# A change to a kernel

A Trainium2 kernel in Tile for eight cores. Each change is traced through the code before it is run; then its result is given, and at the end why.

## The inputs

From the reference program:

~~~python
D_MODEL = 1024
BATCH = 1
SEQ = 1024
DEPTH = 2
DEC_BATCH = 1
DEC_SEQ = 512
PAST_LEN = 128
N_META = 16
HEAD_DIM = 64
BLOCK = 128
WINDOW = 128
ROPE_THETA = 10000.0
EPS = 1e-6
NEG_INF = -1e30
A_WIDTH = D_MODEL // 2
A_HEADS = A_WIDTH // HEAD_DIM
A_KV_HEADS = A_HEADS // 4
A_GROUP = A_HEADS // A_KV_HEADS
B_WIDTH = D_MODEL - A_WIDTH
B_VDIM = 2 * HEAD_DIM
B_HEADS = B_WIDTH // B_VDIM
MIX_WIDTH = A_WIDTH + B_WIDTH
A_Q = A_HEADS * HEAD_DIM
A_KV = A_KV_HEADS * HEAD_DIM
B_QK = 2 * B_HEADS * HEAD_DIM
IN_SIZES = (A_Q, A_KV, A_KV, A_WIDTH, B_QK, B_QK, B_WIDTH, B_WIDTH)
IN_WIDTH = A_Q + 2 * A_KV + A_WIDTH + 2 * B_QK + 2 * B_WIDTH
kernel_name = 'hymba_style_window_gqa_diff_attn_encoder'
_drawn_inputs = setup_float32
def setup_float32(seed: int = 0) -> dict:
    key = jax.random.key(0)
    ks = jax.random.split(key, 14)
    f32 = jnp.float32
    return {
        'x_prompt': jax.random.normal(ks[0], (BATCH, SEQ, D_MODEL), f32),
        'x_sample': jax.random.normal(ks[1], (DEC_BATCH, DEC_SEQ, D_MODEL), f32),
        'meta_tokens': jax.random.normal(ks[2], (N_META, D_MODEL), f32),
        'w_in': jax.random.normal(ks[3], (DEPTH, D_MODEL, IN_WIDTH), f32) * D_MODEL ** -0.5,
        'w_out': jax.random.normal(ks[4], (DEPTH, MIX_WIDTH, D_MODEL), f32) * MIX_WIDTH ** -0.5,
        'pre_norm_g': 1.0 + 0.02 * jax.random.normal(ks[5], (DEPTH, D_MODEL), f32),
        'post_norm_g': 1.0 + 0.02 * jax.random.normal(ks[6], (DEPTH, D_MODEL), f32),
        'sink_logits': 0.5 * jax.random.normal(ks[7], (DEPTH, A_HEADS), f32),
        'lambda_q1': 0.1 * jax.random.normal(ks[8], (DEPTH, HEAD_DIM), f32),
        'lambda_k1': 0.1 * jax.random.normal(ks[9], (DEPTH, HEAD_DIM), f32),
        'lambda_q2': 0.1 * jax.random.normal(ks[10], (DEPTH, HEAD_DIM), f32),
        'lambda_k2': 0.1 * jax.random.normal(ks[11], (DEPTH, HEAD_DIM), f32),
        'subln_g': 1.0 + 0.02 * jax.random.normal(ks[12], (DEPTH, B_VDIM), f32),
    }
def setup_float32(seed=0):
    import zlib
    import numpy as np
    out = dict(_drawn_inputs(seed))
    spreads = {}
    factors = {}
    for name, (base, spread) in spreads.items():
        noise = np.random.default_rng([zlib.crc32(name.encode()), seed]).standard_normal(out[name].shape)
        drawn = base * np.exp(spread * noise) if base else spread * noise
        out[name] = __import__('jax').numpy.asarray(drawn.astype(out[name].dtype))
    for name, factor in factors.items():
        out[name] = (out[name] * factor).astype(out[name].dtype)
    return out
def setup_inputs():
    return {k: jnp.asarray(v).astype(jnp.bfloat16) for k, v in setup_float32(0).items()}
~~~

## The kernel

This version passes the check below. Parts that the changes do not touch are left out, as marked.

~~~python
import math
from contextlib import ExitStack
import numpy as np
import ml_dtypes
import concourse.bass as bass
from concourse import mybir
from concourse.libnrt import PhysicalAddress, get_dma_mask_from_physical, logical_to_physical_core_id
F32 = mybir.dt.float32
BF = mybir.dt.bfloat16
ALU = mybir.AluOpType
ACTF = mybir.ActivationFunctionType
AX = mybir.AxisListType
# ... lines 13 to 63 left out
def emit(tc, ins, outs, tabs, safe, flag):
    tab_d, cst_d, mm_d = tabs
    nc = tc.nc
    V, A, P, G = nc.vector, nc.scalar, nc.tensor, nc.gpsimd
# ... lines 68 to 70 left out
    def after(d, trig):
        tc.add_manual_dep(
            d.ins, trig.ins.name,
            mybir.DependencyInfo(mybir.DependencyClass.Sync, mybir.DependencyReason.DATA),
            reason="dma order")
    with tc.sbuf_pool(name="const", bufs=1) as cp, \
# ... lines 77 to 84 left out
        def misc(name, dt=F32):
            return pp.tile([128, 512 if dt == F32 else 1024], dt, name=name, tag="misc", bufs=1)
        A.preload_act_table_set(LOADSETS)
        with tc.manual_schedule():
            ends = {}
            def open_gather():
                ends["P"] = wp.tile([128, 8, 1024], BF, name="ea", tag="w_aq")
                ends["S"] = wp.tile([64, 8, 1024], BF, name="eb", tag="w_ag") if safe else wp.tile([128, 4, 1024], BF, name="eb", tag="w_bk")
                shared = [ends["P"][:], ends["S"][:]] + ([] if safe else [oka[:]])
                return stack.enter_context(tc.collective(replica_groups=GROUPS, shared_outs=shared, sems=4))
            def gather(cc, i, src, dst, stores, whole=None):
                if whole is None:
                    whole = stores[0][1]
                def store():
                    for o, t, trig in stores:
                        d = nc.sync.dma_start(out=o, in_=t)
                        if trig is not None:
                            after(d, trig)
# ... lines 103 to 175 left out
            w_specs = {"kv": (512, 256), "bk": (1792, 512), "bv": (2304, 512), "aq": (0, 512), "bq": (1280, 512),
                       "ag": (768, 512), "bg": (2816, 512)}
            W = {}
            def load_w(l, nm):
                off, n = w_specs[nm]
                if nm in ("aq", "ag"):
                    W[nm[1], l] = wp.tile([128, 8, 1024], BF, name=f"w_{nm}{l}", tag=f"w_{nm}")
                if nm[1] in "qg":
                    lo = 512 * (nm[0] == "b")
                    t = W[nm[1], l][:, :, lo:lo + 512]
                else:
                    t = wp.tile([128, 8, n], BF, name=f"w_{nm}{l}", tag=f"w_{nm}")
                src = w_in[l].rearrange("(k p) c -> p k c", p=128)
                W[nm, l] = t
                return [nc.sync.dma_start(out=t[:, :, :], in_=src[:, :, off:off + n])]
# ... lines 191 to 195 left out
            for nm in ("kv", "bk", "aq", "bv", "bq"):
                load_w(0, nm)
# ... lines 198 to 206 left out
                nc.gpsimd.dma_start(out=mmask[:].rearrange("p s f -> p (s f)"), in_=mm_d[:, :])
                sinkf = cp.tile([128, 2], F32, name="sinkf")
                sink8 = cp.tile([128, 2], F32, name="sink8")
                V.tensor_copy(sinkf[:], sinkt[:])
                V.tensor_scalar(sink8[:], sinkf[:], 8.0, None, ALU.mult)
            pgb = cp.tile([128, 1024], BF, name="pgb")
            nc.gpsimd.dma_start(out=pgb[:], in_=ins["post_norm_g"][1].partition_broadcast(128))
            epst = cp.tile([128, 2], F32, name="epst")
            V.memset(epst[:, 0:1], EPS)
            V.memset(epst[:, 1:2], 1.0)
            vm = cp.tile([128, 2], F32, name="vm")
            V.tensor_copy(vm[:], cst[:, 768:770])
            vec = cp.tile([128, 34], F32, name="vec")
            vecb = cp.tile([128, 34], BF, name="vecb")
            def vectors(r0, r1):
                pv = misc(f"pvec{r0}", BF)
                n = r1 - r0
                P.transpose(pv[:, 0:n], (vrow2 if r0 else vrow)[:], ident[0:n, 0:n])
                V.tensor_copy(vec[:, r0:r1], pv[:, 0:r1 - r0])
                if r0 == 0:
                    V.tensor_copy(vecb[:, r0:r1], vec[:, r0:r1])
            vectors(0, 16)
            def pre_g(l, c):
                return vec[:, 8 * l + c:8 * l + c + 1]
            def post_g(l, c):
                return vec[:, 16 + 8 * l + c:16 + 8 * l + c + 1]
            VBs = ap.tile([128, 6, 129], BF, name="VBs")
            VAs = ap.tile([128, 6, 65], BF, name="VAs")
            RL = ap.tile([128, 2, 32], F32, name="RL")
            sndv = ap.tile([128, 8, 194], BF, name="sndvP")
            PQ = ap.tile([128, 400], BF, name="PQ")
            G.memset(RL[:], 1.0)
            for s in "SP":
                G.memset(Q["A", s][64:128, :, :], 0.0)
                G.memset(Q["B", s][0:64, :, :], 0.0)
            G.memset(sndv[:, :, 128:129], 1.0)
            G.memset(sndv[:, :, 193:194], 1.0)
            G.memset(VBs[:, 0:4, 128:129], 1.0)
            G.memset(VAs[:, 0:4, 64:65], 1.0)
            G.memset(PQ[:, 288:400], 0.0)
            PAs = {s: ap.tile([128, FS[s] // 16 if s == "P" else 4, 3, 128], BF, name=f"PA{s}") for s in "PS"}
            V.tensor_copy(VBs[:, 4:6, 128], vm[:])
            V.tensor_copy(VAs[:, 4:6, 64], vm[:])
            xT, hT, sq = {}, {}, {}
            def newT(d, nm, s, l, bufs=2):
                d[s] = dp.tile([128, 8, FS[s]], BF, name=f"{nm}{s}{l}", tag=f"{nm}{s}", bufs=bufs)
                return d[s]
            for s, x, n in (("S", xb, 68), ("P", xa, 128)):
                F = FS[s]
                newT(xT, "xT", s, 0), newT(hT, "hT", s, 0), newT(sq, "sq", s, 0, 1)
                pt = acc(f"ptx{s}", BF)
                ptv = pt[:, 0:8 * F].rearrange("p (c t) -> p c t", t=F)
                for c in range(8):
                    P.transpose(ptv[:, c, :], x[0:n, 128 * c:128 * c + 128], ident[0:n, 0:n])
                g_b = vec[:, 0:8].unsqueeze(2).to_broadcast([128, 8, F])
                A.activation(sq[s][:], ptv, ACTF.Square)
                V.tensor_tensor(hT[s][:], ptv, g_b, ALU.mult)
                V.tensor_copy(xT[s][:], ptv)
            def rsqrt(out, in_, n, nparts=128, tmp=None):
                t = out if tmp is None else tmp
                A.activation(t, in_, ACTF.Ln, bias=epst[0:nparts, 0:1], scale=1.0 / n)
                return A.activation(out, t, ACTF.Exp, scale=-0.5)
            sublns = cp.tile([128, 2], F32, name="sublns")
            lam_init = [0.8 - 0.6 * math.exp(-0.3 * l) for l in range(2)]
            nlam = cp.tile([128, 2], F32, name="nlam")
            es = cp.tile([128, 2], F32, name="es")
            mulB = cp.tile([128, 2], F32, name="mulB")
            def small_vectors():
                vectors(16, 34)
                for l in range(2):
                    V.tensor_scalar(sublns[:, l:l + 1], vec[:, 32 + l:33 + l], 1.0 - lam_init[l], None, ALU.mult)
                lprod = cp.tile([128, 2, 2, 64], F32, name="lprod")
                V.tensor_tensor(lprod[:].rearrange("p a l d -> p a (l d)"), lamv[:, 0::2, :], lamv[:, 1::2, :], ALU.mult)
                lsum = cp.tile([128, 2, 2], F32, name="lsum")
                V.tensor_reduce(lsum[:].rearrange("p a l -> p (a l)"), lprod[:].rearrange("p a l d -> p (a l) d"), AX.X, ALU.add)
                A.activation(lsum[:], lsum[:], ACTF.Exp)
                V.tensor_tensor(nlam[:], lsum[:, 1, :], lsum[:, 0, :], ALU.subtract)
                for l in range(2):
                    V.tensor_scalar(nlam[:, l:l + 1], nlam[:, l:l + 1], -lam_init[l], -1.0, ALU.add, ALU.add)
                V.tensor_scalar(mulB[:], nlam[:], tab[:, 0, T:T + 1], 1.0, ALU.mult, ALU.add)
# ... lines 287 to 293 stand in the diff
                    for c in range(8):
                        P.matmul(pss[:, 0:F], ones, sq[s][:, c, :], start=(c == 0), stop=(c == 7))
                    if s == "P":
                        for c in range(8):
                            P.matmul(pss[:, F:F + 1], sq[s][:, c, :], ones[:, 0:1], start=(c == 0), stop=(c == 7))
                    n = F + (s == "P")
                    r = dp.tile([128, n], F32, name=f"rstd{s}{l}", tag=f"rstd{s}", bufs=1)
                    rsqrt(r[:], pss[:, 0:n], 1024)
                    rstd[s] = r[:, 0:F]
                    rtk[s] = r[:, F:n]
                    c2 = dp.tile([128, 2, F], BF, name=f"cs{s}{l}", tag=f"cs{s}", bufs=1)
                    V.tensor_tensor(c2[:], tab[:, :, T0[s]:T0[s] + F], rstd[s].unsqueeze(1).to_broadcast([128, 2, F]), ALU.mult)
                    cs[s] = c2
                def proj(out, w, n, s):
                    F = FS[s]
                    for k in range(8):
                        for i in range(n):
                            P.matmul(out[:, i * F:(i + 1) * F], w[:, k, 128 * i:128 * i + 128], hT[s][:, k, :],
                                         start=(k == 0 and i == 0), stop=(k == 7), skip_group_check=True)
                    return out[:, 0:n * F].rearrange("p (i t) -> p i t", t=F)
                def rope(src, n, outf, s, name):
                    F = FS[s]
                    raw = dp.tile([128, 4, F], BF, name=name + "raw", tag="raw" + s, bufs=3 if s == "S" else 2)
                    A.activation(raw[:, 0:src.shape[1], :], src, ACTF.Copy)
                    def fin():
                        t1 = dp.tile([128, 4, F], BF, name=name + "t1", tag="t1" + s)
                        t2 = dp.tile([128, 4, F], BF, name=name + "t2", tag="t2" + s)
                        pr = acc(f"{name}rot")
                        prv = pr[:, 0:n * F].rearrange("p (b t) -> p b t", t=F)
                        P.matmul(prv, rot, raw[:, 0:n, :], start=True, stop=True)
                        V.tensor_tensor(t1[:, 0:n, :], raw[:, 0:n, :], cs[s][:, 0, :].unsqueeze(1).to_broadcast([128, n, F]), ALU.mult)
                        V.tensor_tensor(t2[:, 0:n, :], prv, cs[s][:, 1, :].unsqueeze(1).to_broadcast([128, n, F]), ALU.mult)
                        return outf(t1, t2, raw)
                    return fin
                (sndk, sndq, K, ra, rb, sbv, sav, rbv, rav, rvP), cc = opened.pop() if opened else open_collective(l)
                if True:
                    nsem = [0]
                    def a2a(dst, src, pat="R p S f -> S p R f"):
                        sem = cc.sems[nsem[0]]
                        nsem[0] += 1
                        inc = cc.remote_dma_broadcast_einops(dst, src, remote_sem=sem, rearrange=pat)
                        cc.wait_inc(sem, inc, acquire=[dst])
                        return cc.last_trigger
                    done = {}
                    def stage_kv(s):
                        t = proj(big(f"pkv{s}{l}")[:, 0, :], W["kv", l], 2 if s == "S" else 1, s)
                        F = FS[s]
                        def out_ak(t1, t2, raw):
                            akc = dp.tile([128, F], BF, name=f"akc{s}{l}", tag=f"akc{s}", bufs=1)
                            V.tensor_tensor(akc[:], t1[:, 0, :], t2[:, 0, :], ALU.add)
                            V.tensor_copy(sndk[s][0:64, 0:4, :], akc[0:64, :].unsqueeze(1).to_broadcast([64, 4, F]))
                            V.tensor_copy(sndk[s][0:64, 4:8, :], akc[64:128, :].unsqueeze(1).to_broadcast([64, 4, F]))
                            if s == "S":
                                avc = dp.tile([128, F], BF, name=f"avc{l}", tag="avc", bufs=1)
                                V.tensor_tensor(avc[:], raw[:, 1, :], rstd[s], ALU.mult)
                                V.tensor_copy(sav[:, 0:4, :], avc[0:64, :].unsqueeze(1).to_broadcast([64, 4, F]))
                                V.tensor_copy(sav[:, 4:8, :], avc[64:128, :].unsqueeze(1).to_broadcast([64, 4, F]))
                                a2a(rav[:], sav[:])
                        return rope(t, 1, out_ak, s, f"ak{s}{l}")
                    def stage_bk(s):
                        t = proj(big(f"pbk{s}{l}")[:, 0, :], W["bk", l], 4, s)
                        def out_bk(t1, t2, raw):
                            V.tensor_tensor(sndk[s][64:128, 0::2, :], t1[0:64], t2[0:64], ALU.add)
                            done["k", s] = V.tensor_tensor(sndk[s][64:128, 1::2, :], t1[64:128], t2[64:128], ALU.add)
                            a2a(K[s][:], sndk[s][:])
                        return rope(t, 4, out_bk, s, f"bk{s}{l}")
                    def stage_q(s, h):
                        nm = "aq" if h == 0 else "bq"
                        t = proj(big(f"pq{h}{s}{l}")[:, 0, :], W[nm, l], 4, s)
                        def out_q(t1, t2, raw):
                            for e in range(2):
                                r = slice(64 * e, 64 * e + 64)
                                done["q" + str(h), s] = V.tensor_tensor(sndq[s][64 * h:64 * h + 64, e::2, :], t1[r], t2[r], ALU.add)
                            r = slice(64 * h, 64 * h + 64)
                            a2a(Q["AB"[h], s][r], sndq[s][r])
                        return rope(t, 4, out_q, s, f"q{h}{s}{l}")
                    def stage_v(s):
                        t = big(f"pv{s}{l}")
                        F = FS[s]
                        if s == "S":
# ... lines 374 to 379 left out
                        def fin():
                            if s == "S":
                                V.tensor_tensor(sbv[:, 0::2, :], tv, rstd[s].unsqueeze(1).to_broadcast([128, 4, F]), ALU.mult)
                                done["v", s] = V.tensor_copy(sbv[:, 1::2, :], sbv[:, 0::2, :])
                                a2a(rbv[:], sbv[:])
                                return
                            sv = sndv[:].rearrange("p (a b) f -> p a b f", b=4)
                            avt = t[:, 1, 0:128].rearrange("p (a d) -> p a d", d=64).unsqueeze(2).to_broadcast([128, 2, 4, 64])
                            A.activation(sv[:, :, :, 129:193], avt, ACTF.Copy, scale=rtk[s])
                            bvt = t[:, 0, :].rearrange("p (a d) -> p a d", d=128)
                            A.activation(sndv[:, 0::2, 0:128], bvt, ACTF.Copy, scale=rtk[s])
                            done["v", s] = V.tensor_copy(sndv[:, 1::2, 0:128], sndv[:, 0::2, 0:128])
                            a2a(rvP[:], sndv[:])
                        return fin
                    gate = {}
                    def gate_mm(s, h, pool):
                        F = FS[s]
                        box = []
                        def piece(k0, n):
# ... lines 399 to 402 left out
                            w = W["ag" if h == 0 else "bg", l]
# ... lines 404 to 431 left out
                    def gate_steps(s, h, pool=misc, late=False):
                        mm, box = gate_mm(s, h, pool)
                        fin = []
                        def f(i):
                            if not fin:
                                fin.extend(gate_fin(s, h, box, late))
                            fin[i]()
                        return mm + [lambda i=i: f(i) for i in range(4)]
# ... lines 440 to 481 left out
                    def put(s, half, dst0, dst1, src, rl, n):
# ... lines 483 to 495 left out
                        done["o" + half, s] = m
# ... lines 497 to 542 left out
                    def steps_A(s):
# ... lines 544 to 552 left out
                        def mm(b, lhs, rhs, stop):
                            g = b // 4
                            if g not in accs:
                                accs[g] = acc(f"oa{l}{s}{g}")
                            m = P.matmul(av(b), lhs, rhs, start=g not in first, stop=stop, skip_group_check=True)
                            first.setdefault(g, m)
# ... lines 559 to 572 left out
                        def outputs(j0):
                            for j in (j0, j0 + 1):
                                for b in range(max(j - 1, 0), min(j + 2, nb)):
                                    mm(b, PA[:, j, b - j + 1, :], vsrc("A", s, j), False)
# ... lines 577 to 586 left out
                        def outputs_m():
                            for b in range(nb):
                                mm(b, PAm[:, b * 128:(b + 1) * 128], vsrc("A", s, nb), True)
# ... lines 590 to 600 left out
                    def steps_B(s):
# ... lines 602 to 620 left out
                        def outputs(j):
# ... lines 622 to 639 left out
                            if j == nb and s == "P":
                                for i in range(3):
                                    A.activation(so["B", s][:, 3 + i, :], accs[1][:, 129 * i:129 * i + 128], ACTF.Copy, scale=rlm[:, i:i + 1])
                                for g, b0, n in ((0, 0, 3), (2, 6, 2)):
                                    v = accs[g][:, 0:129 * n].rearrange("p (b c) -> p b c", c=129)
                                    done["oB", s] = V.scalar_tensor_tensor(so["B", s][:, b0:b0 + n, :], v[:, :, 0:128], mulB[:, l:l + 1], rls[:, ro + b0:ro + b0 + n].unsqueeze(2).to_broadcast([128, n, 128]), ALU.mult, ALU.mult)
# ... lines 646 to 743 left out
                    def owner_diff(s):
                        n = FS[s] if (l == 0 or s == "P") else 64
                        b = rb[s]
                        dd = dp.tile([128, 4, 128], BF, name=f"dd{l}{s}", tag="dd", bufs=1)
                        V.tensor_tensor(dd[0:n], b[0:n, 0::2, :], b[0:n, 1::2, :], ALU.add)
                        dsq = dp.tile([128, 4, 128], BF, name=f"dsq{l}{s}", tag="dsq", bufs=1)
                        dss = dp.tile([128, 4], F32, name=f"dss{l}{s}", tag="dss")
                        dsr = dp.tile([128, 4], F32, name=f"dsr{l}{s}", tag="dsr")
                        dn = dp.tile([128, 4, 128], BF, name=f"dn{l}{s}", tag="dn")
                        ow[s] = dn
                        V.tensor_tensor(dsq[0:n], dd[0:n], dd[0:n], ALU.mult)
                        def total():
                            V.tensor_reduce(dss[0:n], dsq[0:n], AX.X, ALU.add)
                        def norm():
                            for c in range(4):
                                V.tensor_scalar(dn[0:n, c, :], dd[0:n, c, :], dsr[0:n, c:c + 1], None, ALU.mult)
                        return [total, lambda: rsqrt(dsr[0:n], dss[0:n], 128, n, tmp=dss[0:n]), norm]
                    def diff_steps(s):
                        fin = []
                        return [lambda: fin.extend(owner_diff(s))] + [lambda i=i: fin[i]() for i in range(3)]
                    def owner_TA(s):
                        n = 128
                        og[s] = dp.tile([128, 8, FS[s]], BF, name=f"og{s}{l}", tag=f"og{s}", bufs=1)
                        pt = misc(f"pta{s}{l}", BF)
                        ptv = pt[:].rearrange("p (c t) -> p c t", t=128)
                        a2 = ra[s][0:n].rearrange("p r d -> p (r d)")
                        for c in range(4):
                            P.transpose(ptv[:, c, 0:n], a2[:, 128 * c:128 * c + 128], ident[0:n, 0:n])
                        return lambda: V.tensor_tensor(og[s][:, 0:4, 0:n], ptv[:, 0:4, 0:n], gate[s][:, 0:4, 0:n], ALU.mult)
                    def owner_TB(s):
# ... lines 774 to 779 left out
                    def owner_T(s):
# ... lines 781 to 789 left out
                        def fin():
                            V.tensor_tensor(og[s][:, :, 0:n], ptv[:, :, 0:n], gate[s][:, :, 0:n], ALU.mult)
                        return fin
                    class Out:
# ... lines 794 to 802 left out
                        def mm(self, k0, k1):
                            for k in range(k0, k1):
                                for c in range(8):
                                    P.matmul(self.banks[c // 4][:, c % 4, :], W["out", self.l][:, k, 128 * c:128 * c + 128], og[self.s][:, k, 0:self.F],
                                             start=(k == 0 and c % 4 == 0), stop=(k == 7), skip_group_check=True)
# ... lines 808 to 826 left out
                        def squares(self):
                            for b in range(2):
                                self.square(b, self.banks[b])
                        def scaled(self):
                            for b in range(2):
                                self.scale(b, self.banks[b])
                        def steps(self):
                            return [lambda b=b, k=k: self.half(b, k) for b in (0, 1) for k in (0, 4)] + [self.total, lambda: self.part(0), lambda: self.part(1)]
                        def total(self):
                            s, l, F = self.s, self.l, self.F
                            pso = misc(f"pso{s}{l}")
                            for c in range(8):
                                P.matmul(pso[:, 0:F], ones, self.sq[:, c, :], start=(c == 0), stop=(c == 7))
                            rs2f = dp.tile([128, F], F32, name=f"rs2f{s}{l}", tag=f"rs2f{s}", bufs=1)
                            self.rs = dp.tile([128, F], BF, name=f"rs2{s}{l}", tag=f"rs2{s}", bufs=1)
                            rsqrt(self.rs[:], pso[:, 0:F], 1024, tmp=rs2f[:])
                            return self.fin
# ... lines 844 to 860 left out
                        def fin(self):
                            s, l, F = self.s, self.l, self.F
                            xo, x1 = xT[s], newT(xT, "xT", s, l + 1)
                            newT(hT, "hT", s, 1), newT(sq, "sq", s, 1, 1)
                            h = slice(0, 4), slice(4, 8)
                            for c in h:
                                V.tensor_tensor(self.pog[:, c, :], self.pog[:, c, :], self.rs[:].unsqueeze(1).to_broadcast([128, 4, F]), ALU.mult)
                            for c in h:
                                V.tensor_tensor(x1[:, c, 0:F], self.pog[:, c, :], xo[:, c, 0:F], ALU.add)
                                A.activation(sq[s][:, c, :], x1[:, c, :], ACTF.Square)
                            for c in h:
                                V.tensor_tensor(hT[s][:, c, :], x1[:, c, :], vecb[:, 8 + c.start:8 + c.stop].unsqueeze(2).to_broadcast([128, 4, F]), ALU.mult)
# ... lines 873 to 885 left out
                        ys["P"] = ap.tile([128, 1024], BF, name="yP")
                        t = [acc(f"py{h}") for h in range(3)]
                        cols = [(0, 512), (512, 768), (768, 1024)]
                        def mms(h, k0):
                            a, b = cols[h]
                            for k in range(k0, k0 + 4):
                                P.matmul(t[h][:, 0:b - a], og["P"][:, k, :], wo[:, k, a:b], start=(k == 0), stop=(k == 7))
                        return [lambda h=h: mms(h, 0) for h in range(3)] + [lambda: out1b(t, mms, cols)]
                    def out1b(t, mms, cols):
                        yss = dp.tile([128, 3], F32, name="yss", tag="yss")
                        jk = dp.tile([128, 1024], BF, name="jkP", tag="pb", bufs=3)
                        yn = dp.tile([128, 1024], BF, name="ynP", tag="yn", bufs=1)
                        for h, (a, b) in enumerate(cols):
                            mms(h, 4)
                            A.activation(jk[:, a:b], t[h][:, 0:b - a], ACTF.Square, accum_out=yss[:, h:h + 1])
                            if h < 2:
                                V.tensor_tensor(yn[:, a:b], t[h][:, 0:b - a], pgb[:, a:b], ALU.mult)
                        V.tensor_reduce(yss[:, 0:1], yss[:], AX.X, ALU.add)
                        tot = rsqrt(yss[:, 0:1], yss[:, 0:1], 1024)
                        V.tensor_tensor(yn[:, 768:1024], t[2][:, 0:256], pgb[:, 768:1024], ALU.mult)
                        def half(h):
                            c = slice(512 * h, 512 * h + 512)
                            return V.scalar_tensor_tensor(ys["P"][:, c], yn[:, c], yss[:, 0:1], x1s["P"][:, c], ALU.mult, ALU.add)
                        half.total = tot
                        return half
                    def run(items):
                        pend = []
                        for it in list(items) + [None] * 3:
                            new = [it() if it else None]
                            pend = [f for f in [g() for g in pend] + new if callable(f)]
                    def k_(f, *a):
                        return lambda: f(*a)
                    def with_loads(f, args, key, *loads):
                        def go():
                            g = f(*args)
                            def h():
                                r = g()
                                for nm in loads:
                                    for d in (load_wout(l) if nm == "out" else load_w(l, nm)):
                                        after(d, done[key])
                                return r
                            return h
                        return go
                    attn = steps_A("S") + steps_B("S")
                    if l == 0:
                        prenorm("S"), prenorm("P")
                        def opS():
                            operands_S()
                            A.activation(es[:], sinkt[:], ACTF.Exp)
                        last = []
                        def q1S():
                            unpack_S()
                            return stage_q("S", 1)
                        run([k_(stage_kv, "S"), k_(stage_kv, "P"), k_(stage_bk, "S"), k_(stage_bk, "P"),
                             k_(stage_q, "S", 0), k_(stage_q, "P", 0), with_loads(stage_v, ("S",), ("v", "S"), "ag"), k_(stage_v, "P"),
                             q1S, lambda: last.append(with_loads(stage_q, ("P", 1), ("q1", "P"), "bg", "out")()), small_vectors, opS])
                        def loads1():
                            for nm in ("kv", "bk", "aq", "bv"):
                                after(load_w(1, nm)[0], done["oA", "P"])
                        attn += step_metas() + steps_A("P") + steps_B("P")
                        extra, gp = {}, {}
                        def put_at(i, *fs):
                            for j, f in enumerate(fs):
                                extra.setdefault(i + j, []).append(f)
                        def at(k, f):
                            def go():
                                gp[k] = f()
                            return go
                        put_at(0, last[0])
                        put_at(5, *gate_steps("S", 0))
                        gP0 = gate_steps("P", 0)
                        put_at(0, *gP0[0:5])
                        put_at(12, *gate_steps("S", 1))
                        put_at(16, loads1)
                        dS = diff_steps("S")
                        put_at(16, lambda: (dS[0](), dS[1]()), *dS[2:])
                        put_at(19, at("T", k_(owner_T, "S")), lambda: (gp["T"](), gp.update(o=Out("S").steps())))
                        for i, st in enumerate((20, 20, 21, 21, 22)):
                            put_at(st, lambda i=i: gp["o"][i]())
                        put_at(18, *gP0[5:])
                        pipeline(attn, extra)
                        mm, box = gate_mm("P", 1, lambda nm: big(nm)[:, 0, :])
# ... lines 968 to 1011 stand in the diff
                            after(d, done["q1", "S"])
                        prenorm("P")
                        fkv, fbk = stage_kv("P"), stage_bk("P")
                        unpack_S()
                        sg0[2](), sg1[2]()
                        fkv()
                        operands_S()
                        fbk()
                        sg0[3](), sg1[3](), sg0[4](), sg1[4]()
                        sg0[5](), sg1[5]()
                        x1s["P"] = ap.tile([128, 1024], BF, name="x1P", tag="xa")
                        attn += steps_A("P") + steps_B("P")
                        extra, gp = {}, {}
                        def put_at(i, *fs):
                            for j, f in enumerate(fs):
                                extra.setdefault(i + j, []).append(f)
                        def at(k, f):
                            def go():
                                gp[k] = f()
                            return go
                        put_at(0, at("q0", k_(stage_q, "P", 0)))
                        put_at(1, lambda: gp["q0"](), at("v", k_(stage_v, "P")))
                        put_at(2, lambda: gp["v"]())
                        extra[2].insert(0, at("q1", k_(stage_q, "P", 1)))
                        put_at(3, lambda: gp["q1"]())
                        gP0 = gate_steps("P", 0, late=True)
                        put_at(3, *gP0[0:5])
                        dS = diff_steps("S")
                        put_at(15, lambda: (dS[0](), dS[1]()), *dS[2:])
                        put_at(18, at("T", k_(owner_T, "S")), lambda: (gp["T"](), gp.update(o=Out("S"))))
                        put_at(19, lambda: gp["o"].half(0, 0), lambda: gp["o"].half(0, 4))
                        mm, box = gate_mm("P", 1, lambda nm: big(nm)[:, 0, :])
                        put_at(len(attn) + 1, gP0[5])
                        pipeline(attn, extra)
                        stack.close()
                        cc = open_gather()
                        eb, ea = ends["S"], ends["P"]
                        oS = gp["o"]
                        one = lambda nm: big(nm)[:, 0, :]
                        ogA = owner_TA("P")
                        for f in mm:
                            f()
                        gP0[6]()
                        oS.half(1, 0, one)
                        gP0[7]()
                        ogA()
                        g1 = gate_fin("P", 1, box, late=True)
                        g1[0]()
                        oS.half(1, 4, one)
                        g1[1]()
                        py = out1()
                        py[0]()
                        rsS = oS.token_total()
                        py[1](), py[2]()
                        t2 = pp.tile([128, 2, 1024], BF, name="x1t", tag="big", bufs=2)
                        tokP = to_tokens(x1s["P"], "P", t2[:, 0, :])
                        xS = ap.tile([64, 1024], BF, name="xS", tag="xb")
                        tokS = to_tokens(xS, "S", t2[:, 1, :])
                        d = owner_diff("P")
                        d[0]()
                        oS.scale(1, oS.raw[:, 4:8, :])
                        d[1]()
                        g1[2]()
                        rsqrt(rsS[0][:], rsS[1], 1024, 64, tmp=rsS[0][:])
                        d[2]()
                        g1[3]()
                        tokS[0](), tokS[1]()
                        tokP[0](), tokP[1]()
                        ogB = owner_TB("P")
                        t3 = pp.tile([128, 2, 1024], BF, name="pogt", tag="big", bufs=2)
                        for c in range(8):
                            P.transpose(t3[0:64, 0, 128 * c:128 * c + 128], oS.pog[:, c, :], ident)
                        ogB()
                        ys["S"] = ap.tile([64, 1024], BF, name="yS", tag="yS")
                        for c in (slice(0, 512), slice(512, 1024)):
                            V.scalar_tensor_tensor(ys["S"][:, c], t3[0:64, 0, c], rsS[0][:], xS[:, c], ALU.mult, ALU.add)
                        half = py[3]()
                        order = [half.total, half(0)]
                        half(1)
                        if safe:
# ... lines 1092 to 1104 left out
~~~

## The check

Each version is built for the chip and then run in the instruction-level simulator with its race detector on. The run must end, and the outputs must be finite and agree with the reference within bounds. A version can fail by a data race, a semaphore race, a deadlock, NaN or inf, wrong values, a read of memory that it has not written, or a refusal by the build. The simulator fills memory that was never written with NaN and refuses most reads of bytes that still belong to an earlier tile. Tile gives a tile its slot at its first write; tiles of one tag take their slots in the order in which the code first writes them, while other ready work may be reordered; a deadlock over slots is found when the kernel is built.

## Change 1, to the kernel above

~~~diff
--- before.py
+++ after.py
@@ -287,7 +287,7 @@
             rstd, cs, rtk, ys = {}, {}, {}, {}
             def layer(l, tail=None):
                 if tail:
-                    oP, g1, ogA, owner_diff0, owner_TB0 = tail
+                    oP, g1, ogA, d, owner_TB0 = tail
                 def prenorm(s, l=l):
                     F = FS[s]
                     pss = misc(f"pss{s}{l}")
@@ -968,44 +968,44 @@
                         for f in mm:
                             f()
                         gp["o"][5](), gp["o"][6]()
-                        prenorm("S", 1)
                         g1 = gate_fin("P", 1, box)
+                        g1[0]()
                         ogA = owner_TA("P")
                         after(load_w(1, "bq")[0], done["oB", "P"])
                         stack.close()
                         opened.append(open_collective(1))
+                        d = owner_diff("P")
+                        prenorm("S", 1)
                         oP = Out("P")
-                        return oP, g1, ogA, owner_diff, owner_TB
+                        return oP, g1, ogA, d, owner_TB
                     else:
-                        g1[0]()
-                        d = owner_diff0("P")
+                        fkv = stage_kv("S")
+                        d[0]()
+                        fbk = stage_bk("S")
                         after(load_w(1, "ag")[0], ogA())
-                        d[0]()
-                        fkv = stage_kv("S")
-                        fbk = stage_bk("S")
                         d[1]()
                         fkv()
+                        g1[1]()
                         d[2]()
-                        g1[1]()
+                        g1[2]()
+                        oP.mm(0, 4)
+                        ogB = owner_TB0("P")
+                        g1[3]()
+                        ogB()
                         fq0 = stage_q("S", 0)
-                        g1[2]()
                         fbk()
-                        oP.mm(0, 4)
-                        g1[3]()
-                        ogB = owner_TB0("P")
-                        ogB()
+                        after(load_w(1, "bg")[0], done["k", "S"])
+                        oP.mm(4, 8)
+                        oP.squares()
                         fv = stage_v("S")
                         fq0()
-                        oP.mm(4, 8)
-                        after(load_w(1, "bg")[0], done["k", "S"])
+                        oP.scaled()
                         fv()
-                        oP.squares()
+                        oP.total()
                         fq1 = stage_q("S", 1)
-                        oP.scaled()
                         sg0, sg1 = gate_steps("S", 0, acc), gate_steps("S", 1, acc)
-                        oP.total()
+                        oP.fin()
                         sg0[0](), sg0[1]()
-                        oP.fin()
                         sg1[0](), sg1[1]()
                         fq1()
                         for d in load_wout(1):
~~~

### Trace

1. The hunks in order.
- Tail unpacking: `owner_diff0` becomes `d`, already a list of steps.
- Layer-0 end: `prenorm("S", 1)` moves from before `gate_fin` to after `owner_TA("P")`, `stack.close()` and `open_collective(1)`. `g1[0]()` and `owner_diff("P")` move in from layer 1. Touched, among others: PSUM tag `misc`, SBUF tags `dd`, `dsq`, `rstdS`, `csS`.
- Layer-1 start: `stage_kv`, `d[0..2]`, `stage_bk`, `ogA`, `g1[1..3]`, `oP.mm`, `ogB`, `fq0`, `fbk`, the `bg` load, `squares`, `scaled`, `total` and `fin` are reordered. Touched: PSUM tags `big`, `acc`, `misc`.

2. Names. `d[0]`, `d[1]`, `d[2]` exist, since `owner_diff` returns `[total, lambda..., norm]`. It closes over layer 0's `rb` and `l`, so layer 1's unpacked `rb` does not replace it. `for d in load_wout(1)` rebinds `d` only after `d[2]()`. The names close.

3. Does the `bg` load look up a missing key? `after(load_w(1, "bg")[0], done["k", "S"])` now follows `fbk()`, whose `out_bk` sets `done["k", s]`. `W["g", 1]` is made by the `ag` load, which comes earlier. Closed.

4. Does `oP.mm(0, 4)` read unwritten `og`? It reads `og["P"][:, 0:4]`, which `ogA()` writes through `og[s][:, 0:4, 0:n]`; `ogA()` is called earlier. `oP.mm(4, 8)` follows `ogB()`. The body of `owner_TB` is left out, but both old and new code call it and its result before that matmul. Nothing printed breaks here.

5. PSUM held by `Out`. The two banks are now live from `oP.mm(0, 4)` to `oP.scaled()`. Between those calls lie `fbk` and `fq0`, each with one `acc` tile for its rotation, and the projections in `big`. In the old order `fq0` also lay inside that span. Each rotation tile is read by its own `t2` product and then free. The allocation of `Out`'s banks is left out, so this stays open, with no printed contradiction.

6. The `misc` slot. `misc` is declared `tag="misc", bufs=1`: one bank for all its tiles. Old order: `prenorm("S", 1)` wrote `pssS1`, `rsqrt` read it, then `owner_TA("P")` wrote `ptaP0`, and its reader `ogA()` came in layer 1. No printed `misc` tile was first written between those two.
New order: `owner_TA("P")` runs `P.transpose(ptv[:, c, 0:n], ...)` for c = 0, 1, 2, 3, so `ptaP0` takes the slot. Its only reader is the returned `V.tensor_tensor(og[s][:, 0:4, 0:n], ptv[:, 0:4, 0:n], ...)`, still uncalled. Then `prenorm("S", 1)` makes `pssS1` in the same tag, and its first write is `P.matmul(pss[:, 0:F], ones, sq[s][:, 0, :], start=True)`.

7. Can `pssS1` get the slot? It needs `ptaP0` released, which needs the VectorE product of `ogA()`. That product is emitted after `stage_kv("S")`, `d[0]()` and `stage_bk("S")` in layer 1. In front of it on VectorE stands prenorm's `V.tensor_tensor(c2[:], tab..., rstd[s]...)`. That reads `rstd`, written by `rsqrt(r[:], pss[:, 0:n], 1024)` on ScalarE, which needs the eight `pss` matmuls on TensorE. The chain is: `pss` matmul 0 waits for `ogA`'s product; the product stands behind `c2` in VectorE's queue; `c2` waits for `rsqrt`; `rsqrt` waits for `pss` matmul 7. The Trainium skill's PSUM page calls VectorE's queue strict FIFO, so the product cannot pass `c2` at run time.

8. Could the product be placed ahead of `c2` when the order is built? Its operands (`ptaP0`, layer-0 gates, a fresh `og`) do not depend on `pss`, so a reordering scheduler could lift it. The code however runs under `with tc.manual_schedule():`, which by its name and by the hand-placed steps keeps the written order. Under the written order the cycle of step 7 has no exit; other PSUM tags do not help, as `misc` has a single slot.

9. Rest of layer 1. `oP.total()` makes `pso` in `misc`, with its reader `rsqrt` emitted in the same call; the later `prenorm("P")` does the same. These close on their own.

10. Weighing. The data dependencies of the reordered layer-1 steps hold as printed. The moved `prenorm("S", 1)` falls between the write and the only read of a tile in a one-slot tag, and closes a TensorE–ScalarE–VectorE cycle. The forecast is a deadlock over slots found at build, with the remaining doubt being whether the builder lifts `ogA`'s product.

Verdict before the run: it deadlocks (chance of passing: 10 in 100).

### Result

The version deadlocked.

~~~text
concourse.bass_interp.DeadlockException: Deadlock detected!
Tile pssS1_1387 (needed by I-1388, InstMatmult from kernel.py::295) is waiting for a slot of tag 'misc' of pool 'ps' (bufs=1); all of that tag's slots are held by ptaP0_1357.
If the tiles on a line above must be live at the same time, raise bufs= for their tag or give some of them another tag.
Core 0, ins I-1389, InstMatmult from kernel.py::295 deadlocked waiting for instruction I-1388, InstMatmult from kernel.py::295 to start in instruction I-1389
Core 0, ins I-1390, InstMatmult from kernel.py::295 deadlocked waiting for instruction I-1389, InstMatmult from kernel.py::295 to start in instruction I-1390
Core 0, ins I-1397, InstActivation from kernel.py::267 deadlocked waiting for instruction I-1395, InstMatmult from kernel.py::295 to complete in instruction I-1397
Core 0, ins I-1398, InstActivation from kernel.py::268 deadlocked waiting for instruction I-1397, InstActivation from kernel.py::267 to complete in instruction I-1398
Core 0, ins I-1400, InstTensorTensor from kernel.py::305 deadlocked waiting for instruction I-1398, InstActivatio
~~~

## Trying a fix

Steps 6 and 7 found it: `pssS1_1387`, first written by I-1388 at line 295, waits for the single `misc` slot held by `ptaP0_1357`; I-1397, I-1398 and the cut line's I-1400 are the two `rsqrt` activations and prenorm's `c2` product behind it.

~~~diff
--- before.py
+++ after.py
@@ -971,4 +971,5 @@
                         g1 = gate_fin("P", 1, box)
                         g1[0]()
+                        prenorm("S", 1)
                         ogA = owner_TA("P")
                         after(load_w(1, "bq")[0], done["oB", "P"])
@@ -976,5 +977,4 @@
                         opened.append(open_collective(1))
                         d = owner_diff("P")
-                        prenorm("S", 1)
                         oP = Out("P")
                         return oP, g1, ogA, d, owner_TB
~~~

`pssS1` is now written and read by `rsqrt` before `ptaP0` takes `misc`, and no printed line between `owner_TA("P")` and `ogA()` writes another `misc` tile. `g1[0]()` and `owner_diff("P")` stay in layer 0. The remaining risk is a hidden slot cycle in `acc` or `big`: the two output banks now span the rotations of `fbk` and `fq0`. Each rotation needs one tile at a time, so a pass is likely. Chance of passing: 82 in 100.

The patched version passed the check.

The run confirms that the patched order builds and passes, with the two output banks spanning both rotations; the patched version was not run on a chip. The patch cures the fault for the check. It gives up one part of the change: `prenorm("S", 1)` again precedes `owner_TA("P")`, `stack.close()` and `open_collective(1)`. It still follows `g1[0]()`, and the layer-1 reordering is kept.

## Why change 1 failed

Tile releases a slot only when every accessor of its tile is done, and `tag="misc", bufs=1` gives all `misc` tiles one slot. A tile whose reader waits in a returned closure therefore bars every later `misc` tile until that closure's product has run. Here that product stood behind `c2` in VectorE's order, and `c2` depends on `pssS1`, so the wait could not end. Before change 1, `prenorm("S", 1)` stood ahead of `owner_TA("P")`, so `rsqrt` had read its tile before the transposes claimed the slot.

On a chip. The build stops while the instructions are being ordered, so no program exists and nothing reaches a chip.

The trace in hindsight. Steps 6 and 7 decided it. Step 8's doubt, whether `ogA`'s product could be placed ahead of `c2`, is settled by the deadlock: it was not. That step had inferred the fixed order from the name `manual_schedule` and from the hand-placed steps.

Step 5 left the placement of `Out`'s two banks open, and step 4 the body of `owner_TB`, both on left-out lines. The patched version keeps the layer-1 order of change 1, so its pass settles both for this check.

To carry over. When a change moves the first write of a tile, or a use of an earlier tile of its tag, check that a slot can come free. If the tag's slots are all held, the remaining uses of at least the tile whose slot is to be reused must not depend on the new tile or stand in an engine's queue behind work that does. A reader in a returned closure counts where the closure is called.
